# A change to a kernel

A Trainium2 kernel in raw Bass. Each change is traced through the code before it is run; then its result is given, and at the end why.

## The inputs

From the reference program:

~~~python
D_MODEL = 1024
BATCH = 1
SEQ = 512
DEPTH = 2
GRID_W = 64
CTX_LEN = 256
N_MIXERS = 2
N_CONV_LAYERS = (DEPTH + 1) // 2
N_ATTN_LAYERS = DEPTH // 2
CONV_WIDTH = 31
HEAD_DIM = 64
N_HEADS = D_MODEL // HEAD_DIM
N_KV_HEADS = N_HEADS // 4
GQA_GROUP = N_HEADS // N_KV_HEADS
QKV_DIM = (N_HEADS + 2 * N_KV_HEADS) * HEAD_DIM
WINDOW = 128
BLOCK = 128
ROPE_BASE = 10000.0
D_FF = 2816
FFN_CONV_WIDTH = 3
EPS = 1e-6
NEG = -1e30
DEPTH_2 = 1
MEM_LEN = 256
RMS_EPS = 1e-6
F_GROUPS = 8
F_GROUP_DIM = 64
F_WIDTH = F_GROUPS * F_GROUP_DIM
MLA_HEADS = 8
QK_NOPE_DIM = 64
QK_ROPE_DIM = 32
V_HEAD_DIM = 64
Q_LORA_RANK = 384
KV_LORA_RANK = 256
ROPE_THETA = 10000.0
Q_BLOCK = 128
MLA_OUT = MLA_HEADS * V_HEAD_DIM
MIX_WIDTH = F_WIDTH + MLA_OUT
IN_WIDTH = F_WIDTH + Q_LORA_RANK + KV_LORA_RANK + QK_ROPE_DIM
IN_SPLITS = (F_WIDTH, F_WIDTH + Q_LORA_RANK, F_WIDTH + Q_LORA_RANK + KV_LORA_RANK)
MEM_HEADS = 4
MEM_HEAD_DIM = D_MODEL // MEM_HEADS
N_EXPERTS = 16
CAPACITY_FACTOR = 2
def setup_inputs(seed=0):
    out = dict(first_inputs(seed))
    for name, value in second_inputs(seed + 1).items():
        if name != "x":
            out[name + "_2"] = value
    return out
def setup_inputs(seed=0):
    import zlib
    import numpy as np
    out = dict(_drawn_inputs(seed))
    spreads = {}
    factors = {'norm1_g': 3.033,
     'conv_b_pw1': 7.6,
     'conv_b_dw': 4.733,
     'conv_ln_g': 2.764,
     'conv_ln_b': 7.015,
     'conv_b_pw2': 5.133,
     'attn_sink': 64.0,
     'ffn_b_dw': 3.63,
     'g_mix_2': 4.56,
     'g_q_lat_2': 8.0,
     'g_kv_lat_2': 8.0,
     'g_mem_q_2': 8.0,
     'g_mem_kv_2': 8.0,
     'g_ffn_2': 4.058,
     'g_final_2': 8.017}
    for name, (base, spread) in spreads.items():
        noise = np.random.default_rng([zlib.crc32(name.encode()), seed]).standard_normal(out[name].shape)
        drawn = base * np.exp(spread * noise) if base else spread * noise
        out[name] = jnp.asarray(drawn.astype(out[name].dtype))
    for name, factor in factors.items():
        out[name] = (out[name] * factor).astype(out[name].dtype)
    return out
~~~

## The kernel

This version passes the check below. Parts that the changes do not touch are left out, as marked.

~~~python
import collections
import math
from contextlib import contextmanager
import numpy as np
import concourse.bass as bass
from concourse import mybir
F32 = mybir.dt.float32
F32R = mybir.dt.float32r
I32 = mybir.dt.int32
ACT = mybir.ActivationFunctionType
ALU = mybir.AluOpType
AX = mybir.AxisListType
P = 128
D = 1024
KD = D // P
HALF_K = KD // 2
LAT, CTX = 512, 256
TOK = LAT + CTX
# ... lines 19 to 56 left out
class Steps:
# ... lines 58 to 65 left out
    def wait(self):
        self.eng.wait_ge(self.sem, self.base + self.n)
class Program:
    def __init__(self, nc, dram):
        self.nc, self.dram = nc, dram
# ... lines 71 to 80 left out
        self.gap_landed = nc_sem("ada_gap_landed")
        self.expert_landed = [nc_sem(f"expert_landed{i}") for i in range(N_SLOTS)]
        first = self.expert_landed[-1].num + 1
# ... lines 84 to 87 left out
        self.small_end = base + 8192
        at = self.small_end
# ... lines 90 to 99 left out
        self.arena = at
        self.tmp = at + 2 * HID * TOK * 4
# ... lines 102 to 108 left out
        self.G1B = self.keep("G1B", [P, KD, 2], F32)
        self.SC = self.keep("SC", [P, KD, 32], F32)
        self.GAINS = self.keep("GAINS", [P, KD, 1], F32)
# ... lines 112 to 118 stand in the diff
        return self.nc.alloc_sbuf_tensor_at(name, shape, dtype, offset=offset)
    def keep(self, name, shape, dtype):
        t = self.at(name, shape, dtype, self.small)
        self.small += (4 * math.prod(shape[1:]) + 31) // 32 * 32
        assert self.small <= self.small_end, (name, self.small - self.small_end)
# ... lines 124 to 149 left out
        self.prog, self.at_, self.end = prog, (start + 31) // 32 * 32, end
# ... lines 151 to 157 left out
def run_units(eng, n, step):
    rounds = max((n - 4) // 4, 0)
    if rounds > 1:
        with eng.Fori(0, rounds) as i:
            for s in range(4):
                step(i, s)
    elif rounds == 1:
        for s in range(4):
            step(0, s)
    for u in range(4 * rounds, n):
        step(u // 4, u % 4)
def ahead(g, i, s, by):
    if isinstance(i, int) and 4 * i + s + by >= g.n:
        if g.next is None:
# ... lines 172 to 174 left out
def load_ahead(prog, sp, g, i, s):
    to, u = ahead(g, i, s, RAWS)
    if to is None:
# ... lines 178 to 182 left out
    to, _ = ahead(g, i, s, SPLITS)
    if to is None:
        return
    at = g.base + s + SPLITS
# ... lines 187 to 191 left out
    to, _ = ahead(g, i, s, SPLITS)
    if to is None:
        return
    at = g.base + s + SPLITS
# ... lines 196 to 212 left out
def multiply(prog, pe, g, i, s, xh, xl, segments, psum_free, before=0, ready=None):
    slot = (g.base + s) % SPLITS
    pe.wait_ge(prog.weights_lo, g.base + 4 * i + s + 1)
    pe.wait_ge(psum_free, before + 4 * i + s + 1)
# ... lines 217 to 228 left out
def multiply_all(prog, pe, g, xh, xl, segments, psum_free, ready, wait=lambda i, s: None, before=0):
    def step(i, s):
        wait(i, s)
        multiply(prog, pe, g, i, s, xh, xl, segments(4 * i + s), psum_free, before)
    if ready is None:
        run_units(pe, g.n, step)
        return
    multiply_first(prog, pe, g, xh, xl, segments, psum_free, ready, wait, before)
    rounds = max((g.n - 4) // 4, 0)
    for s in range(2, 4):
        step(0, s)
    if rounds > 1:
        with pe.Fori(1, rounds) as i:
            for s in range(4):
                step(i, s)
    for u in range(4 * max(rounds, 1), g.n):
        step(u // 4, u % 4)
def multiply_behind(prog, pe, g, xh, xl, segments, psum_free, ready, before):
    multiply(prog, pe, g, 0, 0, xh, xl, segments, psum_free, before, ready)
    for s in range(1, 4):
        multiply(prog, pe, g, 0, s, xh, xl, segments, psum_free, before)
    for u in range(4, g.n):
        multiply(prog, pe, g, u // 4, u % 4, xh, xl, segments, psum_free, before)
def multiply_first(prog, pe, g, xh, xl, segments, psum_free, ready, wait=lambda i, s: None, before=0):
    for s in range(2):
        pe.wait_ge(prog.weights_lo, g.base + s + 1)
        wait(0, s)
        pe.wait_ge(psum_free, before + s + 1)
    for k in range(g.k):
        ready(k)
        for s in range(2):
            slot = (g.base + s) % SPLITS
            wh, wl = (w[:, slot, k * P:(k + 1) * P] for w in (prog.WHI, prog.WLO))
            for n, (w, x) in enumerate(((wh, xh), (wh, xl), (wl, xh))):
                for a, b, at in products(segments(s)):
                    last = pe.matmul(prog.PS[:, (before + s) % 4, at:at + b - a], w, x[:, k, a:b], start=(k == 0 and n == 0),
# ... lines 265 to 267 left out
def load_first_slices(prog, sp):
    prog.first_ring = prog.at("ADAW_0", [P, ADA_RING, 4 * 512], F32, prog.arena + 45536)
    for n in range(2):
        sp.dma_start(prog.X[:, 4 * n:4 * n + 4, :], prog.dram["xT"][:, 4 * n:4 * n + 4, :]).then_inc(prog.x_landed[n], 16)
    for n in range(ADA_RING):
        sp.dma_start(prog.first_ring[:, n, :], prog.dram["ada"][n]).then_inc(prog.ada_first[n], 16)
def start(prog):
    loaded, consts, silu = prog.sem("loaded"), prog.sem("consts"), prog.sem("silu")
    with prog.block("start") as block:
        @block.sync
        def _(sp):
            sp.dma_start(prog.PRM[:], prog.dram["params"]).then_inc(loaded, 16)
            sp.dma_start(prog.IDENT[:], prog.dram["ident"]).then_inc(loaded, 16)
            sp.dma_start(prog.DELTA[:], prog.dram["delta"]).then_inc(loaded, 16)
# ... lines 282 to 288 left out
        def _(dve):
            dve.memset(prog.ONES[:], 1.0 / D).then_inc(consts, 1)
            dve.memset(prog.EPSC[:], EPS).then_inc(consts, 1)
# ... lines 292 to 298 stand in the diff
    return [tile[:, s, :] for s in range(ADA_RING)]
class Ada:
    def __init__(self, prog, first, end, ring, rows, products=None, turned_at=None, sem=None, landed=None, begun=0):
        self.prog, self.first, self.rounds, self.begun = prog, first, end - first, begun
        self.slots, self.rows = ring, rows
        self.n_slots = len(ring)
        self.products = [prog.PS[:, 0, 0:512]] * self.rounds if products is None else products
        self.turned_at = prog.PS[:, 2, 0:192] if turned_at is None else turned_at
        self.src = prog.dram["ada"]
        sem = sem or prog.sem
        self.landed = [sem(f"ada_landed{s}") for s in range(self.n_slots)] if landed is None else landed
        self.used, self.kept, self.turned = sem("ada_used"), sem("ada_kept"), sem("ada_turned")
        self.step = sem("ada_step")
    def load(self, sp, n):
        slot = (n - self.begun) % self.n_slots
        sp.dma_start(self.slots[slot], self.src[KD * self.first + n]).then_inc(self.landed[slot], 16)
    def load_first(self, sp):
        for n in range(self.begun, self.begun + self.n_slots):
            self.load(sp, n)
    def load_rest(self, sp):
        for n in range(self.n_slots, KD * self.rounds):
            sp.wait_ge(self.used, n - self.n_slots + 1)
            self.load(sp, n)
    def multiply_round(self, pe, i):
        if i >= 1:
            pe.wait_ge(self.kept, i)
        for k in range(KD):
            self.multiply_slice(pe, KD * i + k)
        self.turn_round(pe, i)
    def multiply_slice(self, pe, n):
        k, m = n % KD, n - self.begun
        pe.wait_ge(self.landed[m % self.n_slots], 16 * (m // self.n_slots + 1))
        for j in range(4):
            last = pe.matmul(self.products[n // KD][32 * j:32 * j + 32, :], self.prog.SC[:, k, :],
                             self.slots[m % self.n_slots][:, j * 512:(j + 1) * 512], start=(k == 0), stop=(k == KD - 1))
        last.then_inc(self.used, 1)
    def turn_round(self, pe, i):
        pe.wait_ge(self.kept, i + 1)
        at = 32 * (self.first + i)
        turned = self.turned_at[:, at:at + 32].rearrange("p (j c t) -> p c j t", j=4, c=4)
        for c in range(4):
            last = pe.matmul(turned[:, c, :, :], self.rows[:, c * P:(c + 1) * P], self.prog.prm("pick", 0, 8),
                             start=True, stop=True)
        last.then_inc(self.turned, 1)
    def keep_round(self, act, i):
        act.wait_ge(self.used, KD * (i + 1) - self.begun)
        if i >= 1:
            act.wait_ge(self.turned, i)
        act.activation(self.rows[:], self.products[i], ACT.Copy).then_inc(self.kept, 1)
    def finish(self, dve, parts, gains):
        prog = self.prog
        step = Steps(dve, self.step)
        dve.wait_ge(self.turned, self.rounds)
        for l, a, b in parts:
            bias = PARAMS[f"ada_b{l}"][0]
            step.did(dve.tensor_tensor(prog.MOD[l][:, 8 * a:8 * b, :].rearrange("p a b -> p (a b)"),
                                       self.turned_at[:, 96 * l + 16 * a:96 * l + 16 * b],
                                       prog.PRM[:, bias + 16 * a:bias + 16 * b], ALU.add))
        step.wait()
        for l, n in gains:
            step.did(dve.scalar_tensor_tensor(prog.GAIN[l][n][:], prog.MOD[l][:, 24 * n + 8:24 * n + 16, :], 1.0,
                                              prog.prm3(f"norm{n + 1}_{l}", 2), ALU.add, ALU.mult))
        if (0, 2, 6) in parts:
# ... lines 362 to 373 stand in the diff
        n = (b - a) // 4
        for j in range(4):
            yield slice(32 * j, 32 * j + 32), slice(at, at + n), slice(512 * t, 512 * t + n), a + j * n, a + (j + 1) * n
        at += n
def narrow_parts(segments):
    at = 0
# ... lines 380 to 383 left out
def sum_blocks(prog, pe, sums, x, segments, start, stop):
    for rows, _, cols, a, b in blocks(segments):
        last = pe.matmul(sums[rows, cols], prog.ONES[:, 0:32], x(a, b), start=start, stop=stop)
    return last
def spread_blocks(prog, pe, wide, narrow, segments):
    for rows, cols, _, a, b in blocks(segments):
        pick = prog.IDENT[:, rows.start:rows.start + 1].to_broadcast([P, P])
        last = pe.matmul(wide[:, a:b], pick, narrow[:, cols], start=True, stop=True)
    return last
def chunks_of(pe, norm):
    return norm and (lambda k: pe.wait_ge(norm.lo, k + 1))
class Norm:
    def __init__(self, prog, gain, shift, segments, reg=None):
        self.prog, self.gain, self.shift, self.segments = prog, gain, shift, segments
        self.tok = tok = segments[-1][1]
        self.out_hi, self.out_lo = prog.XNH, prog.XNL
        reg = reg or prog.region(prog.tmp, prog.top)
# ... lines 401 to 409 left out
        self.hi, self.lo = prog.sem("hi"), prog.sem("lo")
# ... lines 411 to 423 left out
    def chunks_on_scalar(self, act):
        for k in range(KD):
            act.wait_ge(self.normed, k + 1)
            if k >= 2:
                act.wait_ge(self.lo, k - 1)
            for t, (a, b) in enumerate(self.segments):
                ins = act.activation(self.scaled[:, k % 2, a:b], self.sq[:, k % 2, a:b], ACT.Identity,
                                     bias=0.0 if self.shift is None else self.shift[:, k, t:t + 1], scale=self.gain[:, k, t:t + 1])
# ... lines 432 to 434 left out
    def on_tensor(self, pe):
        self.sums_on_tensor(pe)
        self.spread_on_tensor(pe)
    def sums_on_tensor(self, pe):
        for k in range(KD):
            pe.wait_ge(self.squared, k + 1)
            sum_blocks(self.prog, pe, self.mean, lambda a, b: self.sq[:, k % 2, a:b], self.segments,
                       k == 0, k == KD - 1).then_inc(self.summed, 1)
    def spread_on_tensor(self, pe):
        pe.wait_ge(self.inverted, 1)
        spread_blocks(self.prog, pe, self.rstd, self.root_of, self.segments).then_inc(self.rstd_done, 1)
# ... lines 446 to 448 left out
    def on_vector(self, dve, behind_first=None):
        self.factor_on_vector(dve)
        dve.wait_ge(self.rstd_done, 1)
        for k in range(KD + 1):
# ... lines 453 to 458 left out
            if k >= 1:
                dve.wait_ge(self.hi, k)
                dve.tensor_tensor(self.out_lo[:, k - 1, 0:self.tok], self.scaled[:, (k - 1) % 2, :],
                                  f32(self.out_hi[:, k - 1, 0:self.tok]), ALU.subtract).then_inc(self.lo, 1)
class Squares:
    def __init__(self, prog, squares, total):
        self.prog, self.sq, self.total = prog, squares, total
        prog.squares = total
# ... lines 467 to 485 left out
class PreparedNorm(Norm):
# ... lines 487 to 496 left out
    def sums_on_tensor(self, pe):
        for j in range(self.count):
            last = pe.matmul(self.mean[:, j:j + 1], self.total[:, j * P:(j + 1) * P], self.prog.ONES[:, 0:1], start=True, stop=True)
        last.then_inc(self.summed, 1)
    def spread_on_tensor(self, pe):
        pe.wait_ge(self.diagonal, 1)
        for a, b in self.segments:
            last = pe.matmul(self.rstd[:, a:b], self.prog.ONES[:], self.diag[:, a:b], start=True, stop=True)
        last.then_inc(self.rstd_done, 1)
# ... lines 506 to 512 left out
def conv_tap(prog, dve, steps, chunk, tap, others=0):
# ... lines 514 to 521 left out
def gated_convolution(prog, g, before):
    with prog.block("pw1") as block:
        before = before(prog.region(prog.arena, prog.arena + 26624))
# ... lines 525 to 527 left out
        prog.convolved = lambda k: C[:, k, :] if k < DVE_CHUNKS else V[:, k, 0:CLEN]
        sig = reg.take("SIG", [P, 2, TOK])
        rows = prog.at("ADAR_2", [P, 512], F32, prog.small_end + 24576)
# ... lines 531 to 536 left out
        psum_free, sigmoid, gated, padded = prog.sem("psum_free"), prog.sem("sigmoid"), prog.sem("gated"), prog.sem("pad")
# ... lines 538 to 541 left out
        ring = prog.at("ADAW_2", [P, LATER_RING, 4 * 512], F32, prog.small_end + 2 * 24576)
        ada = Ada(prog, 1, 3, [ring[:, n, :] for n in range(LATER_RING)], rows)
        late_ring = prog.late_ring = [prog.at(f"ADAL{n}", [P, 4 * 512], F32, prog.arena + at)[:]
                                      for n, at in enumerate((71392, 39392, 47584))]
        PS = prog.PS
        first = Ada(prog, 0, 1, ring_of(prog.first_ring), prog.at("ADAR_0", [P, 512], F32, prog.arena + 79584),
                    sem=lambda n: prog.sem("first_" + n), landed=prog.ada_first)
# ... lines 549 to 551 left out
        def _(sp):
# ... lines 553 to 562 left out
            def step(i, s):
# ... lines 564 to 575 left out
            for n, slot in enumerate(late_ring):
                sp.dma_start(slot, prog.dram["ada"][3 * KD + n]).then_inc(prog.ada_landed[n], 16)
        @block.scalar
        def _(act):
            before.statistics_on_scalar(act, lambda k: act.wait_ge(prog.x_landed[k // 4], 16))
# ... lines 581 to 584 left out
            act.wait_ge(first.step, 2)
            before.chunks_on_scalar(act)
            prog.use_table_of(act, ACT.Sigmoid)
            def step(i, s):
# ... lines 589 to 622 left out
        def _(dve):
# ... lines 624 to 631 left out
            dve.wait_ge(before.lo, KD)
            for a, b in ((0, LAT_AT), (LAT_AT + LAT, CTX_AT), (CTX_AT + CTX, VROOM)):
                dve.memset(V[:, :, a:b], 0.0).then_inc(padded, 1)
            def step(i, s):
# ... lines 636 to 659 left out
            rounds = g.n // 4 - 1
# ... lines 661 to 669 left out
            ada.finish(dve, [(0, 2, 6)], [(0, 1)]).wait()
        @block.tensor
        def _(pe):
            def wait(i, s):
                if s % 2 == 0:
                    pe.wait_ge(gated, 2 * i + s // 2 + 1)
# ... lines 676 to 683 left out
            multiply_all(prog, pe, g, prog.XNH, prog.XNL, lambda u: BOTH, psum_free, chunks_of(pe, before), wait)
# ... lines 685 to 714 left out
class LayerNormSilu:
    def __init__(self, prog):
        self.prog = prog
        reg = prog.region(prog.arena + 58464, prog.arena + 71392)
        self.tmp = reg.take("TMP", [P, 2, TOK])
# ... lines 720 to 722 left out
        rows = reg.take("ADAR", [P, 512])
        self.ada = Ada(prog, 3, 4, prog.late_ring, rows, [prog.PS[:, 2, 0:512]], prog.PS[:, 0, 0:192], landed=prog.ada_landed)
# ... lines 725 to 732 left out
        self.hi, self.lo = prog.sem("hi"), prog.sem("lo")
    def on_scalar(self, act):
# ... lines 735 to 738 left out
        for k in range(KD):
# ... lines 740 to 742 left out
            for a, b, at in self.spans:
                ins = act.activation(self.tmp[:, k % 2, a:b], self.prog.convolved(k)[:, at:at + b - a], ACT.Square)
# ... lines 745 to 749 left out
        for k in range(KD):
            act.wait_ge(self.normed, k + 1)
            if k >= 2:
                act.wait_ge(self.lo, k - 1)
            act.activation(self.full[:, k % 2, :], self.tmp[:, k % 2, :], ACT.Silu, bias=self.prog.prm("ln_b", k),
# ... lines 755 to 757 left out
    def on_tensor(self, pe):
        for k in range(KD):
            chunk = lambda a, b: self.prog.convolved(k)[:, a:b] if a < LAT else self.prog.convolved(k)[:, CCTX + a - LAT:CCTX + b - LAT]
            last = sum_blocks(self.prog, pe, self.mean_sum, chunk, BOTH, k == 0, k == KD - 1)
        last.then_inc(self.summed, 1)
        pe.wait_ge(self.mean_kept, 1)
        spread_blocks(self.prog, pe, self.mean, self.narrow[:, 0, :], BOTH).then_inc(self.mean_done, 1)
        for k in range(KD):
            pe.wait_ge(self.squared, k + 1)
            sum_blocks(self.prog, pe, self.var, lambda a, b: self.tmp[:, k % 2, a:b], BOTH,
                       k == 0, k == KD - 1).then_inc(self.sq_summed, 1)
        for n in range(2):
            self.ada.multiply_slice(pe, n)
        pe.wait_ge(self.inverted, 1)
        spread_blocks(self.prog, pe, self.rstd, self.narrow[:, 1, :], BOTH).then_inc(self.rstd_done, 1)
        for n in range(2, 4):
            self.ada.multiply_slice(pe, n)
    def on_vector(self, dve):
# ... lines 776 to 783 left out
        for k in range(KD + 1):
            if k < KD:
                if k >= 2:
                    dve.wait_ge(self.act_full, k - 1)
                for a, b, at in self.spans:
                    ins = dve.tensor_tensor(self.tmp[:, k % 2, a:b], self.prog.convolved(k)[:, at:at + b - a], self.rstd[:, a:b], ALU.mult)
                ins.then_inc(self.normed, 1)
            if k >= 1:
                dve.wait_ge(self.hi, k)
                dve.tensor_tensor(self.prog.XNL[:, k - 1, :], self.full[:, (k - 1) % 2, :], f32(self.prog.XNH[:, k - 1, :]),
                                  ALU.subtract).then_inc(self.lo, 1)
def convolution_output(prog, g, gate, bias):
    with prog.block(g.name) as block:
        norm = LayerNormSilu(prog)
        ada = norm.ada
        psum_free, scaled = prog.sem("psum_free"), prog.sem("scaled")
        tmp = norm.tmp
        squares = squares_in_arena(prog, TOK)
        @block.sync
        def _(sp):
            for n in range(3, KD):
                sp.wait_ge(ada.used, n - 2)
# ... lines 806 to 811 stand in the diff
            for u in range(g.n):
                if u >= 1:
                    squares.on_scalar(act, u - 1, psum_free, 4 + u)
# ... lines 815 to 818 left out
                for t, a, b, at in pieces(BOTH):
                    ins = act.activation(tmp[:, u % 2, a:b], prog.PS[:, u % 4, at:at + b - a], ACT.Identity, bias=bias(u, t), scale=gate(u, t))
                ins.then_inc(scaled, 1)
                if u == 0:
                    ada.keep_round(act, 0)
            split_hi_ahead(prog, act, g, (g.n - 1) // 4, (g.n - 1) % 4)
            squares.on_scalar(act, g.n - 1, psum_free, 4 + g.n)
        @block.vector
        def _(dve):
            norm.on_vector(dve)
            for u in range(g.n):
                if u < g.n - 1:
                    split_lo_ahead(prog, dve, g, u // 4, u % 4)
                else:
                    squares.on_vector(dve, u - 1)
                    step = ada.finish(dve, [(1, 0, 2)], [(1, 0)])
                dve.wait_ge(scaled, u + 1)
                dve.tensor_tensor(prog.X[:, u, :], tmp[:, u % 2, :], prog.X[:, u, :], ALU.add).then_inc(psum_free, 1)
                if u < g.n - 1:
                    squares.on_vector(dve, u - 1)
                else:
                    split_lo_ahead(prog, dve, g, u // 4, u % 4)
            squares.on_vector(dve, g.n - 1)
            step.wait()
        @block.tensor
        def _(pe):
            norm.on_tensor(pe)
            pe.nop().then_inc(psum_free, 4)
            def ready(k):
                pe.wait_ge(norm.lo, k + 1)
                if k in (3, 6):
                    ada.multiply_slice(pe, 3 + k // 3)
            multiply_first(prog, pe, g, prog.XNH, prog.XNL, lambda u: BOTH, psum_free, ready)
            for n in range(6, KD):
                ada.multiply_slice(pe, n)
            pe.wait_ge(ada.kept, 1)
            for u in range(2, g.n):
                multiply(prog, pe, g, u // 4, u % 4, prog.XNH, prog.XNL, BOTH, psum_free)
# ... lines 857 to 862 stand in the diff
        squares = squares_in_arena(prog, segments[-1][1])
        @block.sync
        def _(sp):
# ... lines 866 to 868 left out
        def _(act):
            for u in range(g.n):
                split_hi_ahead(prog, act, g, u // 4, u % 4)
                squares.on_scalar(act, u, psum_free, 4 + u + 1)
        @block.vector
        def _(dve):
            for u in range(g.n):
                if u < g.n - 1:
                    split_lo_ahead(prog, dve, g, u // 4, u % 4)
                else:
                    squares.on_vector(dve, u - 1)
# ... lines 880 to 884 left out
                if u < g.n - 1:
                    squares.on_vector(dve, u - 1)
                else:
                    split_lo_ahead(prog, dve, g, u // 4, u % 4)
            squares.on_vector(dve, g.n - 1)
# ... lines 890 to 893 left out
def conv_ffn(prog, ups, downs, layer, segments, gate, before, follow=None, totals=None):
    tok = segments[-1][1]
    with prog.block("ffn") as block:
        norm = before()
        reg = prog.region(prog.arena, prog.tmp)
        HH, HL = reg.take("HH", [P, HID, tok], F32R), reg.take("HL", [P, HID, tok], F32R)
        Y = prog.region(prog.tmp, prog.top).take("Y", [P, 4, tok])
        psum_free = prog.sem("psum_free")
        centre, silu, tap = ([prog.sem(f"{n}{grp}") for grp in range(2)] for n in ("centre", "silu", "tap"))
        hidden, hid_hi, hid_lo = ([prog.sem(f"{n}{grp}") for grp in range(2)] for n in ("hidden", "hid_hi", "hid_lo"))
        per = ups[0].n + downs[0].n
        def first(grp, down):
# ... lines 906 to 924 stand in the diff
            @block.gpsimd
            def _(pool):
                after.on_gpsimd(pool)
        @block.scalar
        def _(act):
# ... lines 930 to 942 left out
            def down(grp, i, s):
                split_hi_ahead(prog, act, downs[grp], i, s)
                if grp == 1 and after is not None:
                    after.chunk_on_scalar(act, 4 * i + s)
# ... lines 947 to 952 stand in the diff
                run_units(act, downs[grp].n, lambda i, s: down(grp, i, s))
            if after is not None:
                after.on_scalar(act)
        @block.vector
        def _(dve):
# ... lines 958 to 980 left out
            def down(grp, i, s):
                g, at = downs[grp], first(grp, True)
                u = 4 * i + s
                ends = grp == 1 and squares is not None and u == g.n - 1
                if ends:
                    squares.on_vector(dve, u - 1)
# ... lines 987 to 993 left out
                if grp == 1 and after is not None:
# ... lines 995 to 997 left out
                elif grp == 1 and squares is not None:
                    squares.on_vector(dve, u - 1)
            dve.nop().then_inc(psum_free, 4)
            if after is not None:
                after.prepare_vector(dve)
# ... lines 1003 to 1008 stand in the diff
            if after is not None:
                after.on_vector(dve)
            if squares is not None:
# ... lines 1012 to 1026 stand in the diff
    with prog.block("qkv") as block:
        reg = prog.region(prog.arena, prog.top)
        QT = prog.QT = reg.take("QT", [P, KD, LAT])
        KT = prog.KT = reg.take("KT", [P, 2, TOK])
# ... lines 1031 to 1033 left out
        prog.MASKS = reg.take("MASKS", [P, 2, 5 * BLOCK])
        AXIAL = late.take("AXIAL", [P, 2, LAT])
        ROT = late.take("ROT", [P, P])
        norm = before(late)
        behind = prog.region(late.at_, late.end)
        ring = late.take("ADAW", [P, LATER_RING, 4 * 512])
        rows = late.take("ADAR", [P, 512])
# ... lines 1041 to 1050 stand in the diff
        attention = window_attention(prog, behind, psum_free, lambda u: 4 + u + 1, loaded, roped, sined, ada)
        ahead_of_end = g.n - 4
        rotation = lambda r: upper(r % 2 if r < ahead_of_end else 2 + r % 2)
# ... lines 1054 to 1062 left out
        def _(sp):
            ada.load_first(sp)
            sp.dma_start(AXIAL[:], prog.dram["axial"]).then_inc(loaded, 16)
# ... lines 1066 to 1081 stand in the diff
        @block.tensor
        def _(pe):
            def turn_values(h):
# ... lines 1085 to 1088 left out
            def rotate(r):
# ... lines 1090 to 1094 left out
                pe.wait_ge(psum_free, 4 + first_turned + r + 1)
                if r == ahead_of_end:
                    pe.wait_ge(ada.step, 1)
# ... lines 1098 to 1104 stand in the diff
            pe.nop().then_inc(psum_free, 4)
            multiply_first(prog, pe, g, prog.XNH, prog.XNL, segments, psum_free, chunks_of(pe, norm))
            pe.wait_ge(ada.kept, 1)
            for u in range(2, g.n):
                if u in (4, 5):
                    pe.wait_ge(v_kept, u - 3)
                multiply(prog, pe, g, u // 4, u % 4, prog.XNH, prog.XNL, segments(u), psum_free)
                if u == 2:
                    turn_values(0)
# ... lines 1114 to 1123 stand in the diff
        @block.scalar
        def _(act):
            norm.on_scalar(act)
            ada.keep_round(act, 0)
            for u in range(g.n):
# ... lines 1129 to 1133 left out
                if u == 3:
                    for h in range(2):
                        act.wait_ge(v_turned, h + 1)
# ... lines 1137 to 1143 stand in the diff
        def _(pool):
            pool.wait_ge(loaded, 32)
            for r, t in enumerate(tiles):
# ... lines 1147 to 1154 left out
        def _(dve):
# ... lines 1156 to 1162 left out
                dve.tensor_tensor(tiles[r], part[:, r % 2, :], turned[:, r % 2, :], ALU.add).then_inc(roped, 1)
            norm.on_vector(dve)
            for u in range(g.n):
# ... lines 1166 to 1172 stand in the diff
            attention.maxima(dve, 0)
            rope(g.n - 4)
            attention.maxima(dve, 1)
# ... lines 1176 to 1180 left out
def window_attention(prog, reg, psum_free, kept, loaded, roped, sined, ada):
# ... lines 1182 to 1188 left out
    PS = prog.PS
# ... lines 1190 to 1213 left out
    def first_sinks(pool):
        pool.wait_ge(ada.turned, ada.rounds)
# ... lines 1216 to 1221 left out
    def scores(pe, n):
# ... lines 1223 to 1231 left out
        for h, rows in enumerate(halves):
            pe.matmul(PS[:, h, CTX:2 * CTX], prog.QT[rows, t, b * BLOCK:(b + 1) * BLOCK],
                      prog.KT[rows, t // 4, LAT:TOK], start=True, stop=True)
        for h, rows in enumerate(halves):
# ... lines 1236 to 1350 left out
def mixing_input(prog, w_in, q_up, kv_up, psum_free, base):
# ... lines 1352 to 1358 left out
    prog.mix_end = reg.at_
# ... lines 1360 to 1383 left out
    PS = prog.PS
    upper = lambda slot: PS[:, slot, 512:1024]
# ... lines 1386 to 1399 left out
    hi, lo = prog.sem("hi5"), prog.sem("lo5")
# ... lines 1401 to 1422 left out
    def prepare_sync(sp):
        sp.dma_start(X[:, :, LAT:TOK], prog.dram["memT"]).then_inc(mem_landed, 16)
# ... lines 1425 to 1447 left out
    def on_sync(sp):
        sp.wait_ge(prog.unit_done, w_in.base)
        sp.dma_start(POS[:], prog.dram["positions"]).then_inc(loaded, 16)
        sp.dma_start(ROT[:], prog.dram["rot_rope"]).then_inc(loaded, 16)
        sp.dma_start(GROUP_DFT[:], prog.dram["group_dft"]).then_inc(loaded, 16)
        sp.dma_start(WF[:], prog.dram["w_fourier"]).then_inc(loaded, 16)
        for v, (g, u) in enumerate(units_of):
            load_ahead(prog, sp, g, u // 4, u % 4)
            if v == 6:
                sp.wait_ge(m_kept, 1)
                sp.dma_start(DFT[:], prog.dram["dft"]).then_inc(late, 16)
        sp.wait_ge(late, 16)
        sp.wait_ge(mem_landed, 16)
    def on_tensor(pe):
# ... lines 1462 to 1482 left out
        def rotate(r):
# ... lines 1484 to 1487 left out
            pe.matmul(upper(bank), ROT[:], raw, start=True, stop=True).then_inc(rotated, 1)
# ... lines 1489 to 1531 left out
        pe.wait_ge(lo, 3)
# ... lines 1533 to 1543 left out
        pe.wait_ge(lo, 5)
# ... lines 1545 to 1551 left out
    def on_scalar(act):
# ... lines 1553 to 1558 left out
        def keep_fourier(f):
            act.wait_ge(f_made, f + 1)
            t, half = f // 2, f % 2
            act.activation(PT[:, t, :, 2 * half * P:(2 * half + 2) * P].rearrange("p n (c d) -> p c n d", c=2),
                           upper(f % 4).rearrange("p (c n d) -> p c n d", c=2, n=2), ACT.Copy).then_inc(f_kept, 1)
# ... lines 1564 to 1567 left out
        for v, (g, u) in enumerate(units_of):
# ... lines 1569 to 1576 left out
            if v == 2:
                act.wait_ge(wide, 1)
                act.activation(RSTD[:], upper(1), ACT.Copy).then_inc(rstd_kept, 1)
# ... lines 1580 to 1613 left out
        for r, (raw, _, v, _) in enumerate(roped):
# ... lines 1615 to 1618 left out
    def on_vector(dve):
        steps = Steps(dve, angle)
        def then(instruction):
            steps.did(instruction)
            steps.wait()
# ... lines 1624 to 1637 left out
        def scale_latents():
            dve.wait_ge(spread, 1)
            for k in range(6):
# ... lines 1641 to 1644 left out
                if k >= 1:
                    dve.wait_ge(hi, k)
                    dve.tensor_tensor(UL[:, k - 1, :], U[:, k - 1, :], f32(UH[:, k - 1, :]), ALU.subtract).then_inc(lo, 1)
        def rope(r):
# ... lines 1649 to 1652 left out
            dve.tensor_tensor(turned[:, r % 2, :], upper(bank), SIN[:], ALU.mult).then_inc(sined, 1)
# ... lines 1654 to 1670 left out
        def invert_roots():
# ... lines 1672 to 1674 left out
            mean.wait()
            mean.did(dve.tensor_tensor(ROOTS[:, 1, :], sums[:, 1, :], ROOTS[:, 0, :], ALU.mult))
            mean.wait()
# ... lines 1678 to 1680 left out
            mean.wait()
# ... lines 1682 to 1686 left out
        def rescale_chunk(k):
            dve.scalar_tensor_tensor(X[:, k, 0:LAT], X[:, k, 0:LAT], final[:, k, :], upper(0), ALU.mult, ALU.mult).then_inc(rescaled, 1)
# ... lines 1689 to 1725 left out
def latent_attention(prog):
    with prog.block("mla") as block:
# ... lines 1728 to 1738 left out
        PS, Y = prog.PS, prog.Y
# ... lines 1740 to 1750 left out
        def rows(i):
# ... lines 1752 to 1921 left out
def memory_inputs(prog, gemms):
    with prog.block("mem_in") as block:
# ... lines 1924 to 1932 left out
        PS, XNH, XNL = prog.PS, prog.XNH, prog.XNL
        upper = lambda slot: PS[:, slot, 512:1024]
# ... lines 1935 to 1940 left out
        first = [KD * n for n in range(4)]
        psum_free = prog.sem("psum_free")
        squared, gathered, summed, root = prog.sem("squared"), prog.sem("gathered"), prog.sem("summed"), prog.sem("root")
        inverted, spread, scaled = prog.sem("inverted"), prog.sem("spread"), prog.sem("scaled")
        hi, lo = prog.sem("hi"), prog.sem("lo")
# ... lines 1946 to 1962 left out
        def _(pe):
# ... lines 1964 to 2004 left out
            for v, (n, g, u) in enumerate(units_of):
# ... lines 2006 to 2008 left out
                else:
                    multiply(prog, pe, g, u // 4, u % 4, XNH, XNL, LATENT, psum_free, first[n],
                             (lambda k: pe.wait_ge(lo, k + 1)) if v == first[3] else None)
# ... lines 2012 to 2034 left out
        def _(act):
# ... lines 2036 to 2042 left out
            for v, (n, g, u) in enumerate(units_of):
# ... lines 2044 to 2064 left out
                if 0 <= v - first[2] - 1 < KD:
                    t = v - first[2] - 1
                    act.wait_ge(v_turned, t + 1)
                    act.activation(VT[:, t, :, :].rearrange("p c d -> p (c d)"), upper(3)[:, 0:CTX], ACT.Copy).then_inc(v_kept, 1)
# ... lines 2069 to 2077 left out
            for n in range(STEPS):
                act.wait_ge(turned, n + 1)
                act.activation(PT[:, n % 2, :], upper(2 + n % 2)[:, 0:CTX], ACT.Copy).then_inc(copied, 1)
# ... lines 2081 to 2087 left out
        def _(dve):
# ... lines 2089 to 2110 left out
            def low(k):
                dve.wait_ge(hi, k + 1)
                dve.tensor_tensor(XNL[:, k, 0:LAT], SQ[:, k, :], f32(XNH[:, k, 0:LAT]), ALU.subtract).then_inc(lo, 1)
# ... lines 2114 to 2171 left out
def ring_slots(units):
    slots, before, use = [], [], []
# ... lines 2174 to 2185 left out
class Moe:
    def __init__(self, prog):
        at = prog.small_end + 24576
# ... lines 2189 to 2191 left out
        ring = prog.small_end + 3 * 24576
# ... lines 2193 to 2195 left out
        self.S = prog.at("SLOTS", [P, LAT // P, KEPT_ROWS * CAPACITY], F32R, ring + 32768)
# ... lines 2197 to 2206 left out
        self.R = kept.take("R", [P, KD, P])
# ... lines 2208 to 2215 left out
        self.slots, self.before, self.use = ring_slots(UNITS)
def memory_output(prog, g):
    moe = prog.moe
    with prog.block("router") as block:
# ... lines 2220 to 2227 left out
        psum_free, landed, gained = prog.sem("psum_free"), prog.sem("landed"), prog.sem("gained")
        squared, summed, meant = prog.sem("squared"), prog.sem("summed"), prog.sem("meant")
        root, inverted, step = prog.sem("root"), prog.sem("inverted"), prog.sem("step")
        logitsT, logits_kept, logits = prog.sem("logitsT"), prog.sem("logits_kept"), prog.sem("logits")
        exped, probs, rows, rows_kept = (prog.sem(n) for n in ("exped", "probs", "rows", "rows_kept"))
        turned, scaled, hT_hi, hT_lo = (prog.sem(n) for n in ("turned", "scaled", "hT_hi", "hT_lo"))
        slots, slot_turned, gate_hi = (prog.sem(n) for n in ("slots", "sturned", "gate_hi"))
        PS, E = prog.PS, slice(0, EXPERTS)
        upper = lambda slot: PS[:, slot, 512:1024]
# ... lines 2237 to 2240 left out
        def _(sp):
            sp.dma_start(moe.R[:], prog.dram["router"]).then_inc(landed, 16)
            sp.dma_start(moe.IOTA[:], prog.dram["iota"]).then_inc(landed, 16)
# ... lines 2244 to 2257 left out
        def _(pe):
# ... lines 2259 to 2291 left out
            last.then_inc(rows, 1)
# ... lines 2293 to 2299 left out
        def _(act):
# ... lines 2301 to 2318 left out
            act.activation(RSTD[:], upper(1)[:, 0:NT], ACT.Sqrt, bias=prog.EPSC[:, 0:1]).then_inc(root, 1)
            prog.use_table_of(act, ACT.Exp)
            act.wait_ge(step, 3)
# ... lines 2322 to 2324 left out
            act.wait_ge(rows, 1)
# ... lines 2326 to 2339 left out
        def _(dve):
            steps = Steps(dve, step)
            def then(instruction):
                steps.did(instruction)
                steps.wait()
# ... lines 2345 to 2397 left out
def experts(prog, last_gain, out):
    moe = prog.moe
    with prog.block("moe") as block:
# ... lines 2401 to 2412 left out
        bank = lambda n: prog.PS[:, n // 2, n % 2 * 512:n % 2 * 512 + 512]
# ... lines 2414 to 2430 left out
        def _(sp):
            for g in range(N_SLOTS, UNITS):
                sp.wait_ge(done, moe.before[g] + 1)
# ... lines 2434 to 2439 left out
        def _(pe):
# ... lines 2441 to 2464 left out
            def scatter(e, pair):
# ... lines 2466 to 2470 left out
                for n, y in enumerate((YH, YL)):
                    for half in range(2):
                        rows = slice(64 * half, 64 * half + 64)
# ... lines 2474 to 2633 left out
    prog = Program(nc, dram)
# ... lines 2635 to 2643 left out
    prog.moe = Moe(prog)
# ... lines 2645 to 2662 left out
    for _, stage in stages:
# ... lines 2664 to 2709 left out
        for grp in range(2):
# ... lines 2711 to 2755 left out
    for grp in range(8):
# ... lines 2757 to 2782 left out
        at, n = PARAMS[name]
# ... lines 2784 to 2786 left out
def kernel(**inputs):
# ... lines 2788 to 2791 left out
    dram = {n: nc.dram_tensor(n, a.shape, mybir.dt.from_np(a.dtype), kind="ExternalInput").ap() for n, a in arrays.items()}
# ... lines 2793 to 2796 left out
~~~

## The check

Each version is built for the chip and then run in the instruction-level simulator with its race detector on. The run must end, and the outputs must be finite and agree with the reference within bounds. A version can fail by a data race, a semaphore race, a deadlock, NaN or inf, wrong values, a read of memory that it has not written, or a refusal by the build. The simulator fills memory that was never written with NaN and refuses most reads of bytes that still belong to an earlier tile.

## Change 1, to the kernel above

~~~diff
--- before.py
+++ after.py
@@ -112,7 +112,8 @@
         self.DELTA = self.keep("DELTA", [P, 32], F32)
         self.PS = nc.alloc_psum_tensor("PS", [P, 4, 1024], F32)
         self.gap_products = self.PS[:, 2, 512:1024]
-        self.gap_slices = [self.at(f"ADAG{n}", [P, 4 * 512], F32, self.small_end + 24576 + 8192 * n)[:] for n in range(GAP_SLICES)]
+        self.gap_slices = [[self.at(f"ADAG{r}_{n}", [P, 4 * 512], F32, at + 8192 * n)[:] for n in range(GAP_SLICES)]
+                           for r, at in ((5, self.arena + 9216), (4, self.small_end + 24576))]
     def at(self, name, shape, dtype, offset):
         size = 4 * math.prod(shape[1:])
         assert offset % 32 == 0 and offset + size <= self.top, (name, offset, size, self.top)
@@ -292,7 +293,7 @@
             dve.memset(prog.SC[:], 0.0).then_inc(consts, 1)
 ADA_RING = 4
 LATER_RING = 3
-GAP_ROUND, GAP_SLICES, GAP_FIRST = 4, 6, 4
+GAP_ROUNDS, GAP_SLICES, GAP_FIRST = (5, 4), 6, 4
 ADA_SLICES = 6 * D // 512
 ADA_ROUNDS = 2 * ADA_SLICES // 4
 def ring_of(tile):
@@ -362,12 +363,15 @@
             for t in range(2):
                 step.did(dve.tensor_tensor(prog.G1B[:, :, t], prog.MOD[0][:, 16:24, t], prog.prm("b_pw2", 0, 8), ALU.mult))
         return step
-def multiply_gap_slices(prog, pe, slices):
-    pe.wait_ge(prog.gap_landed, 16 * GAP_SLICES)
+def load_gap_slices(prog, sp, gap):
+    for n in range(GAP_SLICES):
+        sp.dma_start(prog.gap_slices[gap][n], prog.dram["ada"][KD * GAP_ROUNDS[gap] + n]).then_inc(prog.gap_landed, 16)
+def multiply_gap_slices(prog, pe, gap, slices):
+    pe.wait_ge(prog.gap_landed, 16 * GAP_SLICES * (gap + 1))
     for n in slices:
         for j in range(4):
             pe.matmul(prog.gap_products[32 * j:32 * j + 32, :], prog.SC[:, n, :],
-                      prog.gap_slices[n][:, j * 512:(j + 1) * 512], start=(n == 0), stop=False)
+                      prog.gap_slices[gap][n][:, j * 512:(j + 1) * 512], start=(n == 0), stop=False)
 def blocks(segments):
     at = 0
     for t, (a, b) in enumerate(segments):
@@ -806,6 +810,9 @@
                 ada.load(sp, n)
             for u in range(g.n):
                 load_ahead(prog, sp, g, u // 4, u % 4)
+                if u == 3:
+                    sp.wait_ge(ada.used, KD)
+                    load_gap_slices(prog, sp, 0)
         @block.scalar
         def _(act):
             norm.on_scalar(act)
@@ -857,6 +864,8 @@
                 if u == 6:
                     pe.wait_ge(psum_free, 4 + 5)
                     ada.turn_round(pe, 0)
+            pe.wait_ge(psum_free, 4 + g.n - 1)
+            multiply_gap_slices(prog, pe, 0, range(GAP_FIRST))
 def project(prog, g, xh, xl, segments, gate):
     with prog.block(g.name) as block:
         psum_free = prog.sem("psum_free")
@@ -906,19 +915,23 @@
             return per * grp + (ups[0].n if down else 0)
         after = follow and follow(psum_free, 2 * per)
         squares = totals and totals(prog, tok)
+        if squares is not None:
+            ada = Ada(prog, GAP_ROUNDS[0], GAP_ROUNDS[0] + 1, prog.gap_slices[0][:2], prog.at("ADAR_5", [P, 512], F32, prog.tmp + 13056),
+                      [prog.gap_products], prog.PS[:, 2, 0:192], begun=GAP_SLICES)
         def coef(grp, i, s, n):
             return prog.prm(f"ffn{layer}", (2 * HID * grp + 4 * i + s) * 4 + n)
         @block.sync
         def _(sp):
             if after is not None:
                 after.prepare_sync(sp)
+            if squares is not None:
+                ada.load_first(sp)
             for grp in range(2):
                 run_units(sp, ups[grp].n, lambda i, s: load_ahead(prog, sp, ups[grp], i, s))
                 run_units(sp, downs[grp].n, lambda i, s: load_ahead(prog, sp, downs[grp], i, s))
                 if grp == 1 and squares is not None:
                     sp.wait_ge(prog.unit_done, ups[1].base + ups[1].n)
-                    for n in range(GAP_SLICES):
-                        sp.dma_start(prog.gap_slices[n], prog.dram["ada"][KD * GAP_ROUND + n]).then_inc(prog.gap_landed, 16)
+                    load_gap_slices(prog, sp, 1)
             if after is not None:
                 after.on_sync(sp)
         if after is not None:
@@ -947,6 +960,8 @@
                 if grp == 1 and squares is not None:
                     squares.on_scalar(act, 4 * i + s, psum_free, 4 + first(1, True) + 4 * i + s + 1)
             norm.on_scalar(act)
+            if squares is not None:
+                ada.keep_round(act, 0)
             prog.use_table_of(act, ACT.Silu)
             for grp in range(2):
                 run_units(act, ups[grp].n, lambda i, s: up(grp, i, s))
@@ -1003,6 +1018,8 @@
             for grp in range(2):
                 dve.nop().then_inc(hid_lo[grp], 2)
             norm.on_vector(dve)
+            if squares is not None:
+                ada.finish(dve, [(1, 4, 6)], [(1, 1)])
             for grp in range(2):
                 run_units(dve, ups[grp].n, lambda i, s: up(grp, i, s))
                 run_units(dve, downs[grp].n, lambda i, s: down(grp, i, s))
@@ -1012,15 +1029,29 @@
                 squares.on_vector(dve, KD - 1)
         @block.tensor
         def _(pe):
-            norm.on_tensor(pe)
+            def chunk_ready(k):
+                pe.wait_ge(norm.lo, k + 1)
+                if squares is not None and k == KD - 1:
+                    ada.turn_round(pe, 0)
+            def third_slot(i, s):
+                if squares is not None and isinstance(i, int) and (i, s) == (0, 2):
+                    pe.wait_ge(ada.step, 1)
+            norm.sums_on_tensor(pe)
+            if squares is not None:
+                multiply_gap_slices(prog, pe, 0, range(GAP_FIRST, GAP_SLICES))
+            norm.spread_on_tensor(pe)
+            if squares is not None:
+                for n in range(GAP_SLICES, KD):
+                    ada.multiply_slice(pe, n)
             for grp in range(2):
                 multiply_all(prog, pe, ups[grp], prog.XNH, prog.XNL, lambda u: segments, psum_free,
-                             None if grp else chunks_of(pe, norm), before=first(grp, False))
+                             None if grp else chunk_ready, third_slot if grp == 0 else lambda i, s: None,
+                             before=first(grp, False))
                 multiply_behind(prog, pe, downs[grp], HH, HL, segments, psum_free,
                                 lambda k: pe.wait_ge(hid_lo[grp], 2 + k + 1), first(grp, True))
             if squares is not None:
                 pe.wait_ge(psum_free, 4 + first(1, True) + KD - 1)
-                multiply_gap_slices(prog, pe, range(GAP_FIRST))
+                multiply_gap_slices(prog, pe, 1, range(GAP_FIRST))
             if after is not None:
                 after.on_tensor(pe)
 def window_qkv(prog, g, before):
@@ -1041,10 +1072,8 @@
         part, turned = norm.sq[:, :, 0:LAT], norm.scaled[:, :, 0:LAT]
         PS = prog.PS
         upper = lambda slot: PS[:, slot, 512:1024]
-        ada = Ada(prog, GAP_ROUND, ADA_ROUNDS, [ring[:, n, :] for n in range(LATER_RING)], rows, [upper(2), upper(3)],
-                  PS[:, 2, 512:704], begun=GAP_SLICES)
-        slices = {4: range(8, 11), 5: range(11, 14), 6: range(14, 16)}
-        turns = {4: 0, 9: 1}
+        ada = Ada(prog, GAP_ROUNDS[1], GAP_ROUNDS[1] + 1, [ring[:, n, :] for n in range(KD - GAP_SLICES)], rows,
+                  [prog.gap_products], PS[:, 2, 512:704], begun=GAP_SLICES)
         psum_free, loaded = prog.sem("psum_free"), prog.sem("loaded")
         v_turned, v_kept = prog.sem("v_turned"), prog.sem("v_kept")
         rotated, cosined, sined, roped = prog.sem("rotated"), prog.sem("cosined"), prog.sem("sined"), prog.sem("roped")
@@ -1066,16 +1095,9 @@
             sp.dma_start(ROT[:], prog.dram["rot_head"]).then_inc(loaded, 16)
             for u in range(2):
                 load_ahead(prog, sp, g, u // 4, u % 4)
-            for n in range(GAP_SLICES, KD):
-                sp.wait_ge(ada.used, n - GAP_SLICES + 1)
-                ada.load(sp, n + LATER_RING)
             for u in range(g.n):
                 if u + 2 < g.n:
                     load_ahead(prog, sp, g, (u + 2) // 4, (u + 2) % 4)
-                for n in slices.get(u, ()):
-                    if n + LATER_RING < KD * ada.rounds:
-                        sp.wait_ge(ada.used, n - GAP_SLICES + 1)
-                        ada.load(sp, n + LATER_RING)
             sp.wait_ge(ada.turned, ada.rounds)
             sp.dma_start(prog.MASKS[:], prog.dram["masks"]).then_inc(loaded, 16)
             sp.wait_ge(loaded, 48)
@@ -1098,7 +1120,7 @@
                     pe.wait_ge(ada.kept, ada.rounds)
                 pe.matmul(rotation(r), ROT[:], tiles[r], start=True, stop=True).then_inc(rotated, 1)
             norm.sums_on_tensor(pe)
-            multiply_gap_slices(prog, pe, range(GAP_FIRST, GAP_SLICES))
+            multiply_gap_slices(prog, pe, 1, range(GAP_FIRST, GAP_SLICES))
             norm.spread_on_tensor(pe)
             for n in range(GAP_SLICES, KD):
                 ada.multiply_slice(pe, n)
@@ -1114,10 +1136,8 @@
                     turn_values(1)
                 if u >= 3:
                     rotate(u - 3)
-                for n in slices.get(u, ()):
-                    ada.multiply_slice(pe, n)
-                if u in turns:
-                    ada.turn_round(pe, turns[u])
+                if u == 4:
+                    ada.turn_round(pe, 0)
             attention.scores(pe, 0)
             rotate(g.n - 3)
             attention.rest_on_tensor(pe)
@@ -1137,7 +1157,6 @@
                         act.activation(VT[:, :, h * P:(h + 1) * P], PS[:, h, 0:TOK].rearrange("p (c d) -> p c d", d=P),
                                        ACT.Copy).then_inc(v_kept, 1)
                 if u == 8:
-                    ada.keep_round(act, 1)
                     prog.use_table_of(act, ACT.Exp)
             attention.on_scalar(act, lambda: split_hi_ahead(prog, act, g, (g.n - 1) // 4, (g.n - 1) % 4))
         @block.gpsimd
@@ -1166,7 +1185,7 @@
                 if u >= 4:
                     rope(u - 4)
                 if u == 10:
-                    ada.finish(dve, [(1, 2, 6)], [(1, 1)]).wait()
+                    ada.finish(dve, [(1, 2, 4)], []).wait()
                 if u < g.n - 1:
                     split_lo_ahead(prog, dve, g, u // 4, u % 4)
             attention.prepare(dve)
~~~

### Trace

1. Hunks in order.
   - `gap_slices` becomes two sets of six 8192-byte tiles, at `arena + 9216` (round 5) and `small_end + 24576` (round 4).
   - `GAP_ROUND` becomes `GAP_ROUNDS = (5, 4)`.
   - `load_gap_slices` and `multiply_gap_slices` take a gap index. The waits become 96 and 192.
   - `convolution_output`: SP loads gap 0 after `u == 3`, and PE multiplies slices 0..3 into `PS[:, 2, 512:1024]` at the end.
   - `conv_ffn`: a new `Ada` for round 5, `ADAR_5` at `tmp + 13056`, slices 4..7, `keep_round`, `finish`, `chunk_ready`, `third_slot`.
   - `window_qkv`: `Ada` shrinks to round 4. The reloads, `slices`, the second keep and the second turn go. `finish` keeps part (1, 2, 4) and no gains.

2. Who owns arena bytes 9216..58368 in `convolution_output`? The late ring holds round 3 at 39392..47584 and 47584..55776, which overlaps gap tiles 3, 4 and 5, and convolved data is read through `prog.convolved`. SP issues the loads after `sp.wait_ge(ada.used, KD)`. `used` is 8 only after slice 7, which PE issues after `multiply_first`, whose `ready(7)` waited `norm.lo` 8. DVE's `lo` 8 follows `normed` 8 and `hi` 8, so the reads of convolved data and of `full` are over, and every ring slice has been multiplied. The norm scratch begins at 58464, above 58368, so `tmp`, which lives to the last unit, is clear. The squares lines are left out. A `[P, 2, TOK]` pair and a `[P, TOK]` total would come to 6144 + 3072 = 9216, which meets the new start exactly.

3. Can that SP wait hang? Before it, SP has issued `load_ahead` for u = 0..3, and slices 3..7 were loaded in the earlier loop. PE needs units 0 and 1 and slices 4..7 to reach `used` = 8. `keep_round` on ScalarE at u = 0 needs the same 8. Nothing here depends on raw weights of later units, so no cycle exists.

4. Is the bank free at the end of that block? `pe.wait_ge(psum_free, 4 + g.n - 1)` with g.n = 8 waits for 11, and unit 6 (slot 2) raises `psum_free` to 4 + 7 = 11. Unit 7 sits in slot 3. Round 3's turned columns sit in slot 0, another bank. Slice 0 starts with `start=True`, and the sum stays open with `stop=False`. DVE's unit 7 needs nothing from PE after this point, so the wait is met.

5. `gap_landed`: the six gap 0 DMAs bring 96, and PE waits for all of them in `convolution_output`. Gap 1 is issued near the end of the ffn block and waited for at 192. The two sets are never in flight together. The repeated wait at 96 in ffn is already met.

6. ffn, PE start: `sums_on_tensor`, slices 4 and 5, `spread_on_tensor`, then slices 6 and 7. `ada.load_first` loads n = 6, 7 into slots 0 and 1, which held slices 0 and 1 of round 5, consumed in the previous block. The source rows are 46 and 47 of 48. `multiply_slice(6)` has m = 0 and waits for 16, slice 7 has m = 1, and k = 7 carries stop. Could the norm's sums clear the open bank? The Trainium skill's PSUM page says a `start` matmul clears bits over its whole bank. The `mean` and `rstd` addresses are left out. The qkv block already holds the open sum in this bank across the sums and spread order, with `norm.spread_on_tensor` falling between slice 5 and slice 6, and its norm must therefore avoid the bank. That the ffn norm is of the same class follows from the squares gathered in `convolution_output`, not from a printed line.

7. `ADAR_5` is 2048 bytes, at tmp + 13056..15104. `Y` is 4·768·4 = 12288 bytes from tmp, so it ends below. Norm tiles: two pairs of 6144 plus 192 floats (768) give 13056. If a diagonal tile lies beyond, is it overwritten too soon? ScalarE writes rows only after `used` reaches 2. PE's slices 6 and 7 follow the spread matmuls, and the TensorE page says matmuls complete in program order. The diagonal is therefore read by then. The left-out layout decides whether `scaled` reaches that far, and `top` is not printed either. arena + 82688 is about 1 KiB above the end of `ADAR_0` (81632), so no printed line refuses it.

8. ffn handshake. ScalarE finishes `norm.on_scalar`, then `keep_round` waits for `used` ≥ 8 − 6 = 2. PE in `chunk_ready(7)` waits for `lo` 8, then `kept` 1, and turns into `PS[:, 2, 160:192]`. DVE's `finish` waits for `turned` 1 and reads 96 + 64..96 + 96 = 160..192, the same columns. ScalarE needs no GEMM result before its keep, so no cycle. The accumulating units are in slots 0 and 1, so the `start=True` of the turns harms neither.

9. Does unit 2 overwrite slot 2 too early? `psum_free` has 4 in advance, but `third_slot(0, 2)` waits for `ada.step` 1, which the MOD add raises after reading the lower bank. `kept` precedes `turned`, so the upper bank was read as well. The call comes from `multiply_all`'s `step(0, s)` with i = 0. Loop registers fail `isinstance`. GAIN[1][1] reads MOD rows 32..40, inside the rows 32..48 just written, after `step.wait()`.

10. HH and HL cover the gap 0 tiles. ScalarE reaches its first up unit after `used` 2, and DVE reaches its own after `turned` 1. Both follow the last read of those tiles. The later ffn has `squares` None in the new branches if it uses `follow`, and then touches nothing new.

11. qkv: slices 6 and 7 sit in two ring slots that are loaded once, so the deleted reload waits guard nothing. Round 4 is turned at u = 4 into columns 128..160, and `finish` at u = 10 reads 96 + 32..96 + 64, the same. MOD 16..32 and 32..48 together cover the old 16..48.

12. `turned` now completes at u = 4 instead of 9. `first_sinks` may then write `behind`, which covers ring and rows. Both were last read by that turn or earlier. The MASKS load also waits on `turned`. Could it help `loaded` reach 32? SP reaches it only after its full weight loop, and PE has issued `rotate(0)`, which reads ROT, before the turn. Its own wait is in left-out lines, but the order relative to the turn is kept. `attention.scores` still follows on PE.

13. Nothing traced fails. The riskiest new access is the reuse of arena memory under the convolved data, closed by `sp.wait_ge(ada.used, KD)`. The unit 2 write to slot 2 is closed by `pe.wait_ge(ada.step, 1)`. What remains is the unseen norm layout near tmp + 13056. The forecast is a pass.

Verdict before the run: it passes the check (chance of passing: 82 in 100).

### Result

The version passed the check. It also gave the right result on a Trainium2 chip.

## Why change 1 passed

A near version failed with a data race:

~~~text
PsumBankConflict: PSUM bank conflict (core 0): Activation READ(PS) and the earlier PE WRITE(PS) both use PSUM bank 0, partitions 0-31, and nothing orders them: the earlier instruction is PE instruction #1908 and engine Activation is only synchronized with PE instructions through #1898.
Prior Instruction I-4516 :  PE Matmult out=[dt.float32@PS_set+390:[[4096, 128], [8, 4], [1, 2]]] in=[dt.float32@PRM_55_set+1011:[[1019, 128], [1, 8]], dt.float32@ADAR_5_3031_set+384:[[512, 128], [1, 128]]] start_tensor_calc=True stop_tensor_calc=True tile_size=(128, 128) tile_position=(0, 0)  update:S[ada_turned_3]++1
[cut]
~~~

From that version to this one:

~~~diff
--- before.py
+++ after.py
@@ -918,5 +918,5 @@
         if squares is not None:
             ada = Ada(prog, GAP_ROUNDS[0], GAP_ROUNDS[0] + 1, prog.gap_slices[0][:2], prog.at("ADAR_5", [P, 512], F32, prog.tmp + 13056),
-                      [prog.gap_products], prog.PS[:, 0, 224:416], begun=GAP_SLICES)
+                      [prog.gap_products], prog.PS[:, 2, 0:192], begun=GAP_SLICES)
         def coef(grp, i, s, n):
             return prog.prm(f"ffn{layer}", (2 * HID * grp + 4 * i + s) * 4 + n)
@@ -1019,8 +1019,8 @@
                 dve.nop().then_inc(hid_lo[grp], 2)
             norm.on_vector(dve)
+            if squares is not None:
+                ada.finish(dve, [(1, 4, 6)], [(1, 1)])
             for grp in range(2):
                 run_units(dve, ups[grp].n, lambda i, s: up(grp, i, s))
-                if grp == 0 and squares is not None:
-                    ada.finish(dve, [(1, 4, 6)], [(1, 1)]).wait()
                 run_units(dve, downs[grp].n, lambda i, s: down(grp, i, s))
             if after is not None:
@@ -1030,7 +1030,11 @@
         @block.tensor
         def _(pe):
-            def turn_kept(i, s):
+            def chunk_ready(k):
+                pe.wait_ge(norm.lo, k + 1)
+                if squares is not None and k == KD - 1:
+                    ada.turn_round(pe, 0)
+            def third_slot(i, s):
                 if squares is not None and isinstance(i, int) and (i, s) == (0, 2):
-                    ada.turn_round(pe, 0)
+                    pe.wait_ge(ada.step, 1)
             norm.sums_on_tensor(pe)
             if squares is not None:
@@ -1042,5 +1046,5 @@
             for grp in range(2):
                 multiply_all(prog, pe, ups[grp], prog.XNH, prog.XNL, lambda u: segments, psum_free,
-                             None if grp else chunks_of(pe, norm), turn_kept if grp == 0 else lambda i, s: None,
+                             None if grp else chunk_ready, third_slot if grp == 0 else lambda i, s: None,
                              before=first(grp, False))
                 multiply_behind(prog, pe, downs[grp], HH, HL, segments, psum_free,
~~~

The change turns round 5 inside the ffn block while GEMM units fill and drain PSUM, so the turn's bank is the easiest thing to get wrong.

The near version used `prog.PS[:, 0, 224:416]` and turned at `(i, s) == (0, 2)`, after units 0 and 1. Round 5 starts at column 224 + 160 = 384, and c = 3 adds 6, giving the message's `PS_set+390`. ScalarE was synchronized with PE only through #1898, while the turn's matmul was #1908. The read is likely up unit 0's drain of slot 0; its lines are left out. Disjoint columns do not help: the skill's PSUM page makes two engines on one bank and quadrant a collision, and the message applies that rule.

Here `prog.PS[:, 2, 0:192]` puts the turn at columns 160..192 of slot 2, and `chunk_ready` issues it at k = 7, while only slots 0 and 1 accumulate. The only printed ScalarE read of slot 2 before unit 2 is `keep_round`'s, in the slot's upper bank, and `turn_round` waits for it through `kept`. `third_slot` holds unit 2 behind `pe.wait_ge(ada.step, 1)`. That step follows the MOD add, which waits for `turned` and reads those columns. `finish` now stands before the up units, so DVE reaches it without needing unit 2.

The trace in hindsight. The forecast was right. Steps 8 and 9 decided it: the turn lies in slot 2, apart from the accumulating slots 0 and 1, and unit 2 waits for `ada.step` 1. The recounted values agree: 96 and 192 for `gap_landed`, 11 for `psum_free`, 2 for `used`, columns 160..192, and arena + 82688 against 81632.

Step 2's squares size, step 6's place of `mean` and `rstd`, step 7's norm layout and `top`, and step 12's wait in `rotate` rested on left-out lines. The pass settles those doubts for this version in the simulator. On the chip only a right result is reported.

To carry over. When a side product is turned into PSUM between GEMM units, check by bank, not by column, which engine may still be draining that slot. Then find the wait that holds the slot's next unit until the turned values are read.
